# A change to a kernel

A Trainium2 kernel in Tile. Each change is traced through the code before it is run; then its result is given, and at the end why.

## The inputs

From the reference program:

~~~python
D_MODEL = 1024
BATCH = 1
SEQ = 256
DEPTH = 2
CHUNK = 64
MEM_LEN = 256
QBLOCK = 128
EPS = 1e-6
DIFF_HEADS = 4
DIFF_DK = 64
DIFF_DV = 2 * DIFF_DK
DIFF_SCALE = DIFF_DK ** -0.5
MLA_HEADS = 4
MLA_NOPE = 128
MLA_ROPE = 64
MLA_DV = 128
MLA_Q_LORA = 256
MLA_KV_LORA = 128
MLA_SCALE = (MLA_NOPE + MLA_ROPE) ** -0.5
ROPE_BASE = 10000.0
EVEN_SPLITS = (DIFF_HEADS * 2 * DIFF_DK, DIFF_HEADS * 2 * DIFF_DK, DIFF_HEADS * DIFF_DV, MLA_Q_LORA, MLA_KV_LORA, MLA_ROPE)
EVEN_IN = sum(EVEN_SPLITS)
EVEN_MIX = DIFF_HEADS * DIFF_DV + MLA_HEADS * MLA_DV
SB_HEADS = 16
SB_DH = 64
SB_WIDTH = SB_HEADS * SB_DH
SB_SCALE = SB_DH ** -0.5
XA_HEADS = 4
XA_DH = D_MODEL // XA_HEADS
D_FF = 4 * D_MODEL
N_EVEN = (DEPTH + 1) // 2
N_ODD = DEPTH // 2
kernel_name = 'chunk_causal_hybrid_diff_mla_stickbreak'
_drawn_inputs = setup_inputs
def setup_inputs(seed: int = 0) -> dict:
    key = jax.random.key(seed)
    ks = iter(jax.random.split(key, 40))
    def nrm(shape, scale):
        return jax.random.normal(next(ks), shape, jnp.float32) * scale
    def gain(shape):
        return 1.0 + nrm(shape, 0.02)
    L, E, O, D = DEPTH, N_EVEN, N_ODD, D_MODEL
    return {
        'x': nrm((BATCH, SEQ, D), 1.0),
        'mem': nrm((BATCH, MEM_LEN, D), 1.0),
        'ev_norm': gain((E, D)),
        'ev_w_in': nrm((E, D, EVEN_IN), D ** -0.5),
        'diff_lq1': nrm((E, DIFF_DK), 0.1),
        'diff_lk1': nrm((E, DIFF_DK), 0.1),
        'diff_lq2': nrm((E, DIFF_DK), 0.1),
        'diff_lk2': nrm((E, DIFF_DK), 0.1),
        'diff_subln': gain((E, DIFF_DV)),
        'mla_g_cq': gain((E, MLA_Q_LORA)),
        'mla_w_uq': nrm((E, MLA_Q_LORA, MLA_HEADS * (MLA_NOPE + MLA_ROPE)), MLA_Q_LORA ** -0.5),
        'mla_g_ckv': gain((E, MLA_KV_LORA)),
        'mla_w_ukv': nrm((E, MLA_KV_LORA, MLA_HEADS * (MLA_NOPE + MLA_DV)), MLA_KV_LORA ** -0.5),
        'ev_w_out': nrm((E, EVEN_MIX, D), EVEN_MIX ** -0.5),
        'od_norm': gain((O, D)),
        'sb_w_in': nrm((O, D, 3 * SB_WIDTH), D ** -0.5),
        'sb_w_out': nrm((O, SB_WIDTH, D), SB_WIDTH ** -0.5),
        'xa_norm': gain((L, D)),
        'xa_mem_norm': gain((L, D)),
        'xa_wq': nrm((L, D, D), D ** -0.5),
        'xa_wkv': nrm((L, D, 2 * D), D ** -0.5),
        'xa_wo': nrm((L, D, D), D ** -0.5),
        'mlp_norm': gain((L, D)),
        'mlp_w1': nrm((L, D, D_FF), D ** -0.5),
        'mlp_w2': nrm((L, D_FF, D), D_FF ** -0.5),
        'final_norm': gain((D,)),
    }
def setup_inputs(seed=0):
    import zlib
    import numpy as np
    out = dict(_drawn_inputs(seed))
    spreads = {}
    factors = {'ev_norm': 2.723,
     'diff_lk1': 3.028,
     'diff_lq2': 3.193,
     'diff_subln': 4.658,
     'mla_g_cq': 8.0,
     'mla_g_ckv': 8.0,
     'od_norm': 6.231,
     'xa_norm': 8.0,
     'xa_mem_norm': 8.0,
     'final_norm': 2.793}
    for name, (base, spread) in spreads.items():
        noise = np.random.default_rng([zlib.crc32(name.encode()), seed]).standard_normal(out[name].shape)
        drawn = base * np.exp(spread * noise) if base else spread * noise
        out[name] = __import__('jax').numpy.asarray(drawn.astype(out[name].dtype))
    for name, factor in factors.items():
        out[name] = (out[name] * factor).astype(out[name].dtype)
    return out
~~~

## The kernel

This version passes the check below. Parts that the changes do not touch are left out, as marked.

~~~python
from contextlib import ExitStack
import numpy as np
import concourse.bass as bass
import concourse.tile as tile
from concourse import mybir
from concourse._compat import with_exitstack
F32 = mybir.dt.float32
F32R = mybir.dt.float32r
AF = mybir.ActivationFunctionType
ALU = mybir.AluOpType
AX = mybir.AxisListType
P = 128
T = 256
D = 1024
KT = D // P
EPS = 1e-6
NEG = -1.0e30
LAMBDA_INIT = 0.8 - 0.6
MLA_SCALE = 192.0 ** -0.5
C_ID, C_PERM, C_ONE = 0, 128, 256
C_COS, C_SIN = 384, 640
C_ALIBI = 896
C_MLA = 1920
C_SB = 2176
C_SCAN = 2304
C_END = 2688
G_EV, G_XA, G_MLP, G_OD, G_FIN, G_MEM = 0, (8, 32), (16, 40), 24, 48, (56, 64)
G_SUB, G_CQ, G_CKV = 72, 73, 75
G_END = 76
class Split:
    def __init__(self, kb):
        self.hi = kb.act.tile([P, KT, T], F32R, name="act_hi", tag="act")
        self.lo = kb.act.tile([P, KT, T], F32R, name="act_lo", tag="act")
class Norm(Split):
    def __init__(self, kb, gain, sums=True):
        super().__init__(kb)
        self.kb, self.gain, self.sums, self.acc = kb, gain, sums, None
    def part(self, src, kt):
        nc = self.kb.nc
        g = self.kb.gains[:, self.gain + kt:self.gain + kt + 1]
        nc.scalar.activation(out=self.hi[:, kt, :], in_=src, func=AF.Copy, scale=g)
        nc.vector.scalar_tensor_tensor(out=self.lo[:, kt, :], in0=src, scalar=g,
                                       in1=self.hi[:, kt, :].bitcast(F32),
                                       op0=ALU.mult, op1=ALU.subtract)
        if self.sums:
            self.square(src)
    def square(self, src):
        kb = self.kb
        nc = kb.nc
        sq = kb.t1("sq")
        nc.scalar.activation(out=sq, in_=src, func=AF.Square)
        if self.acc is None:
            self.acc = sq
        else:
            nc.gpsimd.tensor_tensor(out=self.acc, in0=self.acc, in1=sq, op=ALU.add)
    def finish(self, nat=True, out=None):
        return self.kb.rsqrt_mean([self.acc], D, nat=nat, out=out)
class Builder:
    def __init__(self, ctx, tc, aps, out):
        self.tc, self.nc, self.aps, self.out = tc, tc.nc, aps, out
        pool = lambda name, bufs, **kw: ctx.enter_context(tc.tile_pool(name=name, bufs=bufs, **kw))
        self.const = pool("const", 1)
        self.raw = pool("raw", 4)
        self.whp = pool("whp", 4)
        self.wlp = pool("wlp", 4)
        self.act = pool("act", 10)
        self.k1 = pool("k1", 6)
        self.k2 = pool("k2", 10)
        self.k4 = pool("k4", 6)
        self.rt = pool("rt", 3)
        self.tiny = pool("tiny", 16)
        self.psum = pool("psum", 1, space=bass.MemoryType.PSUM)
        self.banks = dict(mm=3, sc=2, tr=1, po=1, sm=1)
    def t1(self, name):
        return self.k1.tile([P, T], F32, name=name, tag="k1")
    def t2(self, name, dt=F32):
        return self.k2.tile([P, 2, T], dt, name=name, tag="k2")
    def tn(self, name):
        return self.tiny.tile([P, 8], F32, name=name, tag="tiny")
    def ps(self, tag):
        return self.psum.tile([P, 512], F32, name="ps_" + tag, tag=tag, bufs=self.banks[tag])
    def ps2(self, tag):
        return self.ps(tag).rearrange("p (a b) -> p a b", a=2)
    def unit(self, name, i, width=1024):
        return self.unit_split(self.unit_load(name, i, width), 2)
    def unit_load(self, name, i, width=1024, parts=1):
        raw = self.raw.tile([P, 1024], F32, name="raw", tag="raw")[:, :width]
        w = width // parts
        for c in range(0, width, w):
            self.nc.sync.dma_start(out=raw[:, c:c + w], in_=self.aps[name][i][:, c:c + w])
        return raw
    def unit_split(self, raw, parts=1):
        nc = self.nc
        width = raw.shape[-1]
        wh = self.whp.tile([P, 1024], F32R, name="wh", tag="wh")[:, :width]
        wl = self.wlp.tile([P, 1024], F32R, name="wl", tag="wl")[:, :width]
        w = width // parts
        for c in range(0, width, w):
            s = slice(c, c + w)
            nc.scalar.copy(out=wh[:, s], in_=raw[:, s])
            nc.vector.tensor_tensor(out=wl[:, s], in0=raw[:, s], in1=wh[:, s].bitcast(F32),
                                    op=ALU.subtract)
        return wh, wl
    def passes(self, out, pairs, start=True, stop=True, pin=False, **kw):
        n = len(pairs)
        def mm(*args, **kws):
            ins = self.nc.tensor.matmul(*args, **kws)
            if pin:
                self.tc.keep_in_program_order(ins)
        for i, ((lh, ll), (rh, rl)) in enumerate(pairs):
            mm(out, lhsT=lh, rhs=rh, start=start and i == 0, stop=False, **kw)
            mm(out, lhsT=lh, rhs=rl, start=False, stop=False, **kw)
            mm(out, lhsT=ll, rhs=rh, start=False, stop=stop and i == n - 1, **kw)
    def split_into(self, hi, lo, src):
        self.nc.scalar.copy(out=hi, in_=src)
        self.nc.vector.tensor_tensor(out=lo, in0=src, in1=hi.bitcast(F32), op=ALU.subtract)
    def split2(self, name, src):
        hl = self.k4.tile([P, 4, T], F32R, name=name, tag="k4")
        self.split_into(hl[:, 0:2, :], hl[:, 2:4, :], src)
        return hl[:, 0:2, :], hl[:, 2:4, :]
    def rsqrt_mean(self, accs, n, w=T, nat=True, out=None):
        ps = self.ps("sm")
        for i, a in enumerate(accs):
            self.nc.tensor.matmul(ps[:, 0:w], lhsT=self.ones, rhs=a, start=i == 0,
                                  stop=i == len(accs) - 1)
        return self.rsqrt_of(ps, n, w, nat, out)
    def rsqrt_of(self, ps, n, w=T, nat=False, out=None):
        nc = self.nc
        if out is not None:
            r = out
        elif w == T:
            r = self.rt.tile([P, 258], F32, name="r", tag="rt")
        else:
            r = self.k2.tile([P, 512], F32, name="r", tag="k2")
        ms = self.k2.tile([P, 512], F32, name="ms", tag="k2")[:, :w]
        y = self.k2.tile([P, 512], F32, name="y", tag="k2")[:, :w]
        nc.scalar.activation(out=y, in_=ps[:, 0:w], func=AF.Ln, scale=1.0 / n, bias=self.eps)
        nc.vector.tensor_scalar(out=ms, in0=ps[:, 0:w], scalar1=1.0 / n, scalar2=EPS,
                                op0=ALU.mult, op1=ALU.add)
        nc.scalar.activation(out=y, in_=y, func=AF.Exp, scale=-0.5)
        nc.vector.tensor_tensor(out=ms, in0=ms, in1=y, op=ALU.mult)
        nc.vector.scalar_tensor_tensor(out=ms, in0=ms, scalar=-0.5, in1=y, op0=ALU.mult, op1=ALU.mult)
        nc.vector.scalar_tensor_tensor(out=r[:, 0:w], in0=ms, scalar=1.5, in1=y, op0=ALU.add,
                                       op1=ALU.mult)
        if nat:
            pt = self.ps("sm")
            for tt in range(2):
                nc.tensor.transpose(out=pt[:, tt * P:(tt + 1) * P], in_=r[:, tt * P:(tt + 1) * P],
                                    identity=self.ident)
            nc.vector.tensor_copy(out=r[:, T:T + 2], in_=pt[:, 0:T:P])
        return r
    def bc2(self, r):
        return r[:, None, 0:T].broadcast_to([P, 2, T])
    def proj_t(self, units, n, ps, i):
        wh, wl = units
        self.passes(ps[:, i, :], [((wh[:, kt * P:(kt + 1) * P], wl[:, kt * P:(kt + 1) * P]),
                                   (n.hi[:, kt, :], n.lo[:, kt, :])) for kt in range(KT)])
    def proj_pair(self, name, i, n):
        ps = self.ps2("mm")
        for k in range(2):
            self.proj_t(self.unit(name, i + k), n, ps, k)
        return ps
    def proj_nat(self, name, i, n):
        ps = self.ps2("mm")
        halves = [self.unit(name, i), self.unit(name, i + 1)]
        for tt in range(2):
            pairs = []
            for kt in range(KT):
                wh, wl = halves[kt // 4]
                s = slice((kt % 4) * T, (kt % 4 + 1) * T)
                ts = slice(tt * P, (tt + 1) * P)
                pairs.append(((n.hi[:, kt, ts], n.lo[:, kt, ts]), (wh[:, s], wl[:, s])))
            self.passes(ps[:, tt, :], pairs)
        return ps
    def evac_nat(self, dst, ps, r):
        for tt in range(2):
            self.nc.scalar.activation(out=dst[:, tt, :], in_=ps[:, tt, :], func=AF.Copy,
                                      scale=r[:, T + tt:T + tt + 1])
    def out_proj(self, name, o, nxt):
        for nt in range(KT):
            u = self.unit(name, nt)
            ps = self.ps2("mm")
            self.proj_t(u, o, ps, 0)
            h = self.hT[:, nt, :]
            self.nc.vector.tensor_tensor(out=h, in0=ps[:, 0, :], in1=h, op=ALU.add)
            nxt.part(h, nt)
    def mem_start(self, l):
        raws = []
        for i in range(2):
            m = self.raw.tile([P, 1024], F32, name="raw", tag="raw")
            self.nc.sync.dma_start(out=m, in_=self.aps["memT"][i])
            raws.append(m)
        n = self.mem_norm[l] = Norm(self, G_MEM[l], sums=l == 0)
        for kt in range(KT):
            n.part(raws[kt // 4][:, (kt % 4) * T:(kt % 4 + 1) * T], kt)
        if l == 0:
            self.rm = self.const.tile([P, 258], F32, name="rm")
            n.finish(out=self.rm)
        self.kT[l] = self.act.tile([P, KT, T], F32, name="kT", tag="act")
        self.vN[l] = self.act.tile([P, 2, D], F32, name="vN", tag="act")
        self.kv_todo[l] = list(range(8))
    def fill(self, l, count):
        nc = self.nc
        for _ in range(count):
            if not self.kv_todo[l]:
                return
            i = self.kv_todo[l].pop(0)
            n = self.mem_norm[l]
            if i < 4:
                ps = self.proj_pair("xkv%d" % l, 2 * i, n)
                nc.vector.tensor_tensor(out=self.kT[l][:, 2 * i:2 * i + 2, :], in0=ps,
                                        in1=self.bc2(self.rm), op=ALU.mult)
            else:
                ps = self.proj_nat("xkv%d" % l, 2 * i, n)
                c = (i - 4) * T
                self.evac_nat(self.vN[l][:, :, c:c + T], ps, self.rm)
    def transposes(self, p2):
        nc = self.nc
        pT = self.k4.tile([P, 2, 384], F32, name="pT", tag="k4")
        for hh in range(2):
            ps = self.ps("tr")
            for b in range(3):
                nc.tensor.transpose(out=ps[:, b * P:(b + 1) * P], in_=p2[:, hh, b * P:(b + 1) * P],
                                    identity=self.ident)
            nc.scalar.copy(out=pT[:, hh, :], in_=ps[:, 0:384])
        return pT
    def pv(self, out, pT, v0, v1):
        nc = self.nc
        nc.tensor.matmul(out, lhsT=v0, rhs=pT[:, 0:T], start=True, stop=False)
        nc.tensor.matmul(out[:, P:T], lhsT=v1, rhs=pT[:, T:384], start=False, stop=True)
    def softmax_rows(self, ps, tabs, scale, normalise):
        nc = self.nc
        lg = self.k4.tile([P, 2, 384], F32, name="lg", tag="k4")
# ... lines 234 to 250 left out
        if normalise:
            for hh in range(2):
                for tt, (a, b) in enumerate(seg):
                    c = 2 * hh + tt
                    nc.vector.tensor_scalar(out=lg[:, hh, a:b], in0=lg[:, hh, a:b],
                                            scalar1=inv[:, c:c + 1], scalar2=None, op0=ALU.mult)
        return lg, inv
    def scores(self, parts):
        ps = self.ps("sc")
        n = len(parts)
        for tt, (a, b, s) in enumerate(((0, 128, 128), (128, 384, 256))):
            for i, (q, k) in enumerate(parts):
                self.nc.tensor.matmul(ps[:, a:b], lhsT=q[:, tt * P:(tt + 1) * P], rhs=k[:, 0:s],
                                      start=i == 0, stop=i == n - 1)
        return ps
    def rope(self, dst, x, w):
        nc = self.nc
        ps = self.ps2("sm")
        nc.tensor.matmul(ps[:, 0:w, :], lhsT=self.perm, rhs=x[:, 0:w, :], start=True, stop=True)
        z = self.t2("rope_z")
        cos = self.cos[:, None, :].broadcast_to([P, w, T])
        sin = self.sin[:, None, :].broadcast_to([P, w, T])
        nc.vector.tensor_tensor(out=z[:, 0:w, :], in0=ps[:, 0:w, :], in1=sin, op=ALU.mult)
        nc.vector.tensor_tensor(out=x[:, 0:w, :], in0=x[:, 0:w, :], in1=cos, op=ALU.mult)
        for rows in dst:
            rs = slice(*rows[0])
            nc.vector.tensor_tensor(out=rows[1], in0=x[rs, 0:w, :], in1=z[rs, 0:w, :], op=ALU.add)
    def mixer0(self, n, nxt, first):
# ... lines 279 to 287 left out
        nc.vector.tensor_tensor(out=ckr, in0=ps_kv, in1=self.bc2(r), op=ALU.mult)
        def latent(x, w, gain):
            hi, lo = self.t2("lat_hi", F32R), self.t2("lat_lo", F32R)
            sq = self.t2("lat_sq")
            nc.scalar.activation(out=sq[:, 0:w, :], in_=x[:, 0:w, :], func=AF.Square)
            for i in range(w):
                g = self.gains[:, gain + i:gain + i + 1]
                nc.scalar.activation(out=hi[:, i, :], in_=x[:, i, :], func=AF.Copy, scale=g)
                nc.vector.scalar_tensor_tensor(out=lo[:, i, :], in0=x[:, i, :], scalar=g,
                                               in1=hi[:, i, :].bitcast(F32),
                                               op0=ALU.mult, op1=ALU.subtract)
            return hi, lo, self.rsqrt_mean([sq[:, i, :] for i in range(w)], P * w, nat=w == 1)
        ch, cl, r_ckv = latent(ckr, 1, G_CKV)
        qh, ql, r_cq = latent(cq, 2, G_CQ)
        def diff_proj(pr):
            ps = self.proj_nat("w_in0", 4 + 6 * pr, n)
            av = self.t2("av")
            self.evac_nat(av, ps, r)
            ps = self.proj_pair("w_in0", 6 + 6 * pr, n)
            q = self.t2("dq")
            nc.vector.scalar_tensor_tensor(out=q, in0=ps, scalar=0.125, in1=self.bc2(r),
                                           op0=ALU.mult, op1=ALU.mult)
            ps = self.proj_pair("w_in0", 8 + 6 * pr, n)
            k = self.t2("dk")
            nc.vector.tensor_tensor(out=k, in0=ps, in1=self.bc2(r), op=ALU.mult)
            return q, k, av
# ... lines 314 to 316 left out
        qk = self.act.tile([P, KT, T], F32, name="mla_qk", tag="act")
        qn, kn = qk[:, 0:4, :], qk[:, 4:8, :]
        qv = self.act.tile([P, KT, T], F32, name="mla_qv", tag="act")
# ... lines 320 to 327 left out
        for tt in range(2):
            ps = self.ps("mm")
# ... lines 330 to 345 left out
        ps = self.ps2("mm")
# ... lines 347 to 362 left out
        def mla_pair(pr):
            ps = [self.scores([(qn[:, h, :], kn[:, h, :]), (qr[:, h, :], kr)])
                  for h in (2 * pr, 2 * pr + 1)]
            p2, _ = self.softmax_rows(ps, (self.mla_mask, self.mla_mask), MLA_SCALE, True)
            pT = self.transposes(p2)
            po = self.ps2("po")
            for hh in range(2):
                c = slice((2 * pr + hh) * P, (2 * pr + hh + 1) * P)
                self.pv(po[:, hh, :], pT[:, hh, :], vb[:, 0, c], vb[:, 1, c])
            k = 4 + 2 * pr
            self.split_into(oh[:, k:k + 2, :], ol[:, k:k + 2, :], po)
        def diff_pair(pr, q, k, av):
            pd = self.k4.tile([P, 2, 384], F32, name="pd", tag="k4")
            for hd in range(2):
                h = 2 * pr + hd
                ps = [self.scores([(q[rs, hd, :], k[rs, hd, :])])
                      for rs in (slice(0, 64), slice(64, 128))]
                tab = self.alibi[:, h * T:(h + 1) * T]
                e, inv = self.softmax_rows(ps, (tab, tab), 1.0, False)
                c2 = self.tn("c2")
                nc.vector.tensor_scalar(out=c2[:, 0:2], in0=inv[:, 2:4], scalar1=self.neglam,
# ... lines 384 to 390 left out
            pT = self.transposes(pd)
            po = self.ps2("po")
            for hd in range(2):
                c = slice(hd * P, (hd + 1) * P)
                self.pv(po[:, hd, :], pT[:, hd, :], av[:, 0, c], av[:, 1, c])
            o = self.t2("do")
            nc.scalar.copy(out=o, in_=po)
            sq = self.t2("dsq")
            nc.scalar.activation(out=sq, in_=po, func=AF.Square)
            rs = self.rsqrt_mean([sq.rearrange("p a b -> p (a b)")], P, w=512, nat=False)
            nc.vector.scalar_tensor_tensor(out=o, in0=o, scalar=self.gsub,
                                           in1=rs.rearrange("p (a b) -> p a b", a=2),
                                           op0=ALU.mult, op1=ALU.mult)
            self.split_into(oh[:, 2 * pr:2 * pr + 2, :], ol[:, 2 * pr:2 * pr + 2, :], o)
        diff_pair(0, *d0)
        mla_pair(0)
        diff_pair(1, *d1)
        mla_pair(1)
        self.fill(0, 8)
        self.out_proj("w_out0", o_all, nxt)
    def mixer1(self, n, nxt):
        nc = self.nc
        o = Split(self)
        r = None
        for g in range(4):
            if r is None:
                r = n.finish()
            ps = self.proj_pair("w_in1", 6 * g, n)
            q = self.t2("sq_q")
            nc.vector.tensor_tensor(out=q, in0=ps, in1=self.bc2(r), op=ALU.mult)
            ps = self.proj_pair("w_in1", 6 * g + 2, n)
            k = self.t2("sq_k")
            nc.vector.tensor_tensor(out=k, in0=ps, in1=self.bc2(r), op=ALU.mult)
            ps = self.proj_nat("w_in1", 6 * g + 4, n)
            v = self.t2("sq_v")
            self.evac_nat(v, ps, r)
            for pp in range(2):
                ps = [self.ps("sc") for _ in range(2)]
                for tt, (a, b, s) in enumerate(((0, 128, 128), (128, 384, 256))):
                    for hh in range(2):
                        rs = slice(64 * hh, 64 * hh + 64)
                        nc.tensor.matmul(ps[hh][:, a:b], lhsT=q[rs, pp, tt * P:(tt + 1) * P],
                                         rhs=k[rs, pp, 0:s], start=True, stop=True)
                beta = self.k4.tile([P, 2, 384], F32, name="beta", tag="k4")
                keep = self.k4.tile([P, 2, 384], F32, name="keep", tag="k4")
                sfx = self.k4.tile([P, 2, 384], F32, name="sfx", tag="k4")
                for hh in range(2):
                    z, bt, kp, c = ps[hh][:, 0:384], beta[:, hh, :], keep[:, hh, :], sfx[:, hh, :]
                    diag = z.rearrange("p (b c) -> p b c", b=3)[:, 0::2, :]
                    nc.vector.tensor_tensor(out=diag, in0=diag, op=ALU.add,
                                            in1=self.sb_mask[:, None, :].broadcast_to([P, 2, P]))
                    nc.scalar.activation(out=kp, in_=z, func=AF.Sigmoid, scale=-0.125)
                    nc.scalar.activation(out=bt, in_=z, func=AF.Sigmoid, scale=0.125)
                    nc.vector.tensor_tensor_scan(out=c[:, ::-1], data0=kp[:, ::-1], data1=self.scan1,
                                                 initial=1.0, op0=ALU.mult, op1=ALU.add)
                    for a, b in ((0, 127), (128, 383)):
                        nc.vector.tensor_tensor(out=bt[:, a:b], in0=bt[:, a:b], in1=c[:, a + 1:b + 1],
                                                op=ALU.mult)
                        nc.gpsimd.memset(bt[:, b:b + 1], 0.0)
                pT = self.transposes(beta)
                po = self.ps("po")[:, 0:T]
                for blk, (a, b, t0) in enumerate(((0, 256, 0), (256, 384, 128))):
                    for hh in range(2):
                        rs = slice(64 * hh, 64 * hh + 64)
                        cs = slice((2 * pp + hh) * 64, (2 * pp + hh) * 64 + 64)
                        nc.tensor.matmul(po[rs, t0:T], lhsT=v[:, blk, cs], rhs=pT[:, hh, a:b],
                                         start=blk == 0, stop=blk == 1)
                kt = 2 * g + pp
                self.split_into(o.hi[:, kt, :], o.lo[:, kt, :], po)
        self.tc.keep_in_program_order(
            nc.scalar.preload_act_table_set("natural_log_exp_and_others"))
        self.fill(1, 2)
        self.out_proj("w_out1", o, nxt)
    def cross(self, l, n, nxt, fills):
        nc = self.nc
        o = Split(self)
        kT, vN = self.kT[l], self.vN[l]
        sc = self.tn("sc")
        r = n.finish()
        nc.vector.tensor_scalar(out=sc[:, 0:2], in0=r[:, T:T + 2], scalar1=1.0 / 16.0, scalar2=None,
                                op0=ALU.mult)
        for h in range(4):
            hs = slice(2 * h, 2 * h + 2)
            kh, kl = self.t2("xkh", F32R), self.t2("xkl", F32R)
            self.split_into(kh, kl, kT[:, hs, :])
            pq = self.proj_pair("wq%d" % l, 2 * h, n)
            qh, ql = self.t2("xqh", F32R), self.t2("xql", F32R)
            self.split_into(qh, ql, pq)
            z = self.ps2("sc")
            for tt in range(2):
                ts = slice(tt * P, (tt + 1) * P)
                self.passes(z[:, tt, :], [((qh[:, i, ts], ql[:, i, ts]), (kh[:, i, :], kl[:, i, :]))
                                          for i in range(2)])
            self.fill(1, fills[h])
            vh, vl = self.split2("xv", vN[:, :, h * T:(h + 1) * T])
            nm, sums, inv = self.tn("nm"), self.tn("sums"), self.tn("inv")
            nc.vector.tensor_reduce(out=nm[:, 0:2], in_=z, axis=AX.X, op=ALU.max, negate=True)
            nc.vector.tensor_tensor(out=nm[:, 0:2], in0=nm[:, 0:2], in1=sc[:, 0:2], op=ALU.mult)
            e = self.t2("xe")
            for tt in range(2):
                nc.scalar.activation(out=e[:, tt, :], in_=z[:, tt, :], func=AF.Exp,
                                     bias=nm[:, tt:tt + 1], scale=sc[:, tt:tt + 1],
                                     accum_out=sums[:, tt:tt + 1])
            nc.vector.reciprocal(out=inv[:, 0:2], in_=sums[:, 0:2])
            for tt in range(2):
                nc.vector.tensor_scalar(out=e[:, tt, :], in0=e[:, tt, :], scalar1=inv[:, tt:tt + 1],
                                        scalar2=None, op0=ALU.mult)
            pst = self.ps2("tr")
            for mb in range(2):
                for tt in range(2):
                    nc.tensor.transpose(out=pst[:, mb, tt * P:(tt + 1) * P],
                                        in_=e[:, tt, mb * P:(mb + 1) * P], identity=self.ident)
            ph, pl = self.split2("xp", pst)
            po = self.ps2("po")
            for i in range(2):
                c = slice(i * P, (i + 1) * P)
                self.passes(po[:, i, :], [((vh[:, mb, c], vl[:, mb, c]), (ph[:, mb, :], pl[:, mb, :]))
                                          for mb in range(2)])
            self.split_into(o.hi[:, hs, :], o.lo[:, hs, :], po)
        self.out_proj("wo%d" % l, o, nxt)
    def mlp_hidden(self, l, j, n, r):
        nc = self.nc
        ps = self.proj_pair("w1_%d" % l, 2 * j, n)
        m = self.t2("m")
        nc.vector.scalar_tensor_tensor(out=m, in0=ps, scalar=0.0, in1=self.bc2(r),
                                       op0=ALU.max, op1=ALU.mult)
        fh, fl = self.t2("fh", F32R), self.t2("fl", F32R)
        nc.scalar.activation(out=fh, in_=m, func=AF.Square)
        nc.vector.tensor_tensor(out=m, in0=m, in1=m, op=ALU.mult)
        nc.vector.tensor_tensor(out=fl, in0=m, in1=fh.bitcast(F32), op=ALU.subtract)
        return fh, fl
    def mlp(self, l, n, nxt):
        nc = self.nc
        accs = None
        fs = []
        TAIL = 2
        def w2_part(j, u, nts):
            wh, wl = u
            fh, fl = fs[j // 2]
            i = j % 2
            for nt in nts:
                s = slice(nt * P, (nt + 1) * P)
                out = accs[nt // 2][:, nt % 2, :]
                self.passes(out, [((wh[:, s], wl[:, s]), (fh[:, i, :], fl[:, i, :]))],
                            start=j == 0 and nt % 2 == 0, stop=j == 31, skip_group_check=True)
        r = None
        tail = []
        for j in range(17):
            if j < 16:
                if r is None:
                    r = n.finish(nat=False)
                fs.append(self.mlp_hidden(l, j, n, r))
            if j == 0:
                continue
            if accs is None:
                accs = [self.ps2(tag) for tag in ("sc", "sc", "tr", "po")]
            for k in (2 * j - 2, 2 * j - 1):
                u = self.unit("w2_%d" % l, k)
                if k < 32 - TAIL:
                    w2_part(k, u, range(8))
                else:
                    tail.append((k, u))
        for pr in range(4):
            for k, u in tail:
                w2_part(k, u, (2 * pr, 2 * pr + 1))
            for i in range(2):
                h = self.hT[:, 2 * pr + i, :]
                nc.vector.tensor_tensor(out=h, in0=accs[pr][:, i, :], in1=h,
                                        op=ALU.add)
                nxt.part(h, 2 * pr + i)
    def mlp_last(self, l, n):
        nc = self.nc
        TAIL = 3
        hn = self.act.tile([P, 2, D], F32, name="hn", tag="act")
        yn = self.act.tile([P, 2, D], F32, name="yn", tag="act")
        gf = self.act.tile([P, KT, T], F32, name="gf", tag="act").rearrange("p a b -> p (a b)")[:, 0:D]
        nc.sync.dma_start(out=gf, in_=self.aps["gfin"].broadcast_to([P, D]))
        fs, tail, accs = [], [], None
        pieces = [(0, 0, 512), (0, 512, 1024), (1, 0, 512), (1, 512, 768), (1, 768, 1024)]
        def w2_part(j, u, p, pin=False):
            tt, a, b = p
            wh, wl = u
            fh, fl = fs[j // 2]
            ts = slice(tt * P, (tt + 1) * P)
            s = slice(a, b)
            self.passes(accs[pieces.index(p)][:, 0:b - a], [((fh[:, j % 2, ts], fl[:, j % 2, ts]), (wh[:, s], wl[:, s]))],
                        start=j == 0, stop=j == 31, pin=pin)
        r = None
        for j in range(17):
            if j < 16:
                if r is None:
                    r = n.finish(nat=False)
                fs.append(self.mlp_hidden(l, j, n, r))
            if j == 0:
                continue
            if accs is None:
                accs = [self.ps(tag) for tag in ("sc", "sc", "tr", "po", "sm")]
            for k in (2 * j - 2, 2 * j - 1):
                u = self.unit("w2_%d" % l, k)
                if k < 32 - TAIL:
                    for p in pieces:
                        w2_part(k, u, p)
                else:
                    tail.append((k, u))
            if 4 <= j < 8:
                tt, c = (j - 4) // 2, j % 2
                pt = self.ps("mm")
                for i in range(4):
                    nc.tensor.transpose(out=pt[:, i * P:(i + 1) * P],
                                        in_=self.hT[:, 4 * c + i, tt * P:(tt + 1) * P],
                                        identity=self.ident)
                nc.scalar.copy(out=hn[:, tt, c * 512:(c + 1) * 512], in_=pt)
        sums = [self.tn("fin") for _ in range(2)]
        nc.gpsimd.tensor_scalar(out=gf, in0=gf, scalar1=-0.5, scalar2=0.0, op0=ALU.mult, op1=ALU.add)
        def gather(p, i, eng):
            tt, a, b = p
            for k, u in tail:
                w2_part(k, u, p, pin=True)
            h = hn[:, tt, a:b]
            nc.vector.tensor_tensor(out=h, in0=accs[pieces.index(p)][:, 0:b - a], in1=h, op=ALU.add)
            sq = self.k2.tile([P, 512], F32, name="sqf", tag="k2")
            nc.scalar.activation(out=sq[:, 0:b - a], in_=h, func=AF.Square,
                                 accum_out=sums[tt][:, i:i + 1])
            eng.tensor_tensor(out=yn[:, tt, a:b], in0=h, in1=gf[:, a:b], op=ALU.mult)
        def partial(tt, n):
            t = sums[tt]
            for i in range(1, n - 1):
                nc.vector.tensor_tensor(out=t[:, 0:1], in0=t[:, 0:1], in1=t[:, i:i + 1], op=ALU.add)
            nc.vector.tensor_scalar(out=t[:, 5:6], in0=t[:, 0:1], scalar1=1.0 / D, scalar2=EPS,
                                    op0=ALU.mult, op1=ALU.add)
        def rstd(tt, n):
            t = sums[tt]
            last, ms, e, y = t[:, n - 1:n], t[:, 4:5], t[:, 5:6], t[:, 6:7]
            nc.scalar.activation(out=y, in_=last, func=AF.Ln, scale=1.0 / D, bias=e)
            nc.vector.tensor_scalar(out=ms, in0=last, scalar1=1.0 / D, scalar2=e,
                                    op0=ALU.mult, op1=ALU.add)
            nc.scalar.activation(out=y, in_=y, func=AF.Exp, scale=-0.5)
            nc.vector.scalar_tensor_tensor(out=ms, in0=y, scalar=y, in1=ms, op0=ALU.mult,
                                           op1=ALU.mult)
            nc.vector.scalar_tensor_tensor(out=y, in0=ms, scalar=-3.0, in1=y, op0=ALU.add,
                                           op1=ALU.mult)
        def store(tt):
            r = sums[tt][:, 6:7]
            for c in range(2):
# ... lines 635 to 637 left out
                elif tt == 0:
                    nc.gpsimd.tensor_scalar(out=y, in0=y, scalar1=r, scalar2=0.0, op0=ALU.mult,
                                            op1=ALU.add)
                else:
                    nc.scalar.activation(out=y, in_=y, func=AF.Copy, scale=r)
                dma = nc.scalar if (tt, c) == (1, 1) else nc.sync
                dma.dma_start(out=self.out[tt * P:(tt + 1) * P, c * 512:(c + 1) * 512], in_=y)
        gather(pieces[0], 0, nc.gpsimd)
# ... lines 646 to 655 left out
    def late_constants(self):
        nc = self.nc
        self.load_c(C_COS, C_END)
        lqk = self.const.tile([P, 4, 64], F32, name="lqk")
        nc.sync.dma_start(out=lqk, in_=self.aps["lam"])
        lam = self.const.tile([P, 4], F32, name="lam")
# ... lines 662 to 664 left out
        nc.scalar.activation(out=lam[:, 0:2], in_=lam[:, 0:2], func=AF.Exp)
        nc.vector.tensor_tensor(out=lam[:, 2:3], in0=lam[:, 0:1], in1=lam[:, 1:2], op=ALU.subtract)
        nc.vector.tensor_scalar(out=lam[:, 2:3], in0=lam[:, 2:3], scalar1=LAMBDA_INIT, scalar2=-1.0,
                                op0=ALU.add, op1=ALU.mult)
        self.neglam = lam[:, 2:3]
        gsub = self.const.tile([P, 1], F32, name="gsub")
# ... lines 671 to 673 left out
    def build(self):
        nc = self.nc
        self.kT, self.vN, self.kv_todo, self.mem_norm = {}, {}, {}, {}
        self.hT = self.const.tile([P, KT, T], F32, name="hT")
        self.gains = self.const.tile([P, G_END], F32, name="gains")
        nc.scalar.preload_act_table_set("natural_log_exp_and_others")
        self.eps = self.const.tile([P, 1], F32, name="eps")
        nc.vector.memset(self.eps, EPS)
        nc.sync.dma_start(out=self.gains, in_=self.aps["gains"])
        zero = self.const.tile([P, 512], mybir.dt.bfloat16, name="zero")
        nc.vector.memset(zero, 0.0)
        warm = self.ps("sm")
        for _ in range(10):
            nc.tensor.matmul(warm, lhsT=zero[:, 0:P], rhs=zero, start=True, stop=True)
        load_x = lambda i: nc.sync.dma_start(out=self.hT[:, 2 * i:2 * i + 2, :], in_=self.aps["xT"][i])
        cst = self.const.tile([P, C_END], F32, name="cst")
        load_c = lambda a, b: nc.sync.dma_start(out=cst[:, a:b], in_=self.aps["cst"][:, a:b])
        col = lambda a, w: cst[:, a:a + w]
        self.ident, self.perm, self.ones = col(C_ID, P), col(C_PERM, P), col(C_ONE, P)
        self.cos, self.sin = col(C_COS, T), col(C_SIN, T)
        self.alibi, self.mla_mask = col(C_ALIBI, 4 * T), col(C_MLA, T)
        self.sb_mask, self.scan1 = col(C_SB, P), col(C_SCAN, 384)
        load_x(0)
        w0 = self.unit_load("w_in0", 0, 1024, 2)
        load_x(1)
        load_x(2)
        load_x(3)
        w1 = self.unit_load("w_in0", 1, 1024, 2)
        self.load_c = load_c
        load_c(0, C_COS)
        n = Norm(self, G_EV, sums=False)
        first = []
        for kt in range(KT):
            h = self.hT[:, kt, :]
            n.part(h, kt)
            sq = self.t1("sq")
            nc.gpsimd.tensor_tensor(out=sq, in0=h, in1=h, op=ALU.mult)
            if kt == 0:
                n.acc = sq
            else:
                nc.gpsimd.tensor_tensor(out=n.acc, in0=n.acc, in1=sq, op=ALU.add)
            if kt == 1:
                first.append(self.unit_split(w0, 2))
        first.append(self.unit_split(w1, 2))
        xa = Norm(self, G_XA[0])
        self.mixer0(n, xa, first)
        self.mem_start(1)
        ml = Norm(self, G_MLP[0])
        self.cross(0, xa, ml, (0,1,1,2))
        od = Norm(self, G_OD)
        self.mlp(0, ml, od)
        xa = Norm(self, G_XA[1])
        self.mixer1(od, xa)
        ml = Norm(self, G_MLP[1])
        self.cross(1, xa, ml, (0,0,1,1))
        self.mlp_last(1, ml)
@with_exitstack
def trunk_kernel(ctx: ExitStack, tc: tile.TileContext, aps, out):
    Builder(ctx, tc, aps, out).build()
def _kt_by_cols(w, cols):
    k, n = w.shape
    a = w.reshape(k // P, P, n // cols, cols).transpose(2, 1, 0, 3)
    return np.ascontiguousarray(a).reshape(n // cols, P, (k // P) * cols)
def _t_units(w):
    return _kt_by_cols(w, P)
def _nat_units(w):
    n = w.shape[1]
    a = w.reshape(2, 4, P, n // T, T).transpose(3, 0, 2, 1, 4)
    return np.ascontiguousarray(a).reshape(n // T * 2, P, 1024)
def _row_units(w):
    return np.ascontiguousarray(w).reshape(w.shape[0] // P, P, w.shape[1])
def _constants():
    c = np.zeros((P, C_END), np.float32)
# ... lines 747 to 770 left out
    c[:, C_SCAN:C_SCAN + 384] = last[::-1]
    return c
def _layout(x, mem, ev_norm, ev_w_in, diff_lq1, diff_lk1, diff_lq2, diff_lk2, diff_subln, mla_g_cq,
            mla_w_uq, mla_g_ckv, mla_w_ukv, ev_w_out, od_norm, sb_w_in, sb_w_out, xa_norm,
# ... lines 775 to 791 left out
    for pr in range(2):
        s = slice(pr * T, (pr + 1) * T)
        parts += [_nat_units(av[:, s]), _t_units(aq[:, s]), _t_units(ak[:, s])]
    a["w_in0"] = np.concatenate(parts, 0)
# ... lines 796 to 804 left out
    for g in range(4):
        s = slice(g * T, (g + 1) * T)
        parts += [_t_units(w[:, 0:1024][:, s]), _t_units(w[:, 1024:2048][:, s]),
                  _nat_units(w[:, 2048:3072][:, s])]
    a["w_in1"] = np.concatenate(parts, 0)
    a["w_out1"] = _t_units(sb_w_out[0])
    for l in range(2):
        a["wq%d" % l] = _t_units(xa_wq[l])
        a["xkv%d" % l] = np.concatenate([_t_units(xa_wkv[l][:, :D]), _nat_units(xa_wkv[l][:, D:])], 0)
        a["wo%d" % l] = _t_units(xa_wo[l])
        a["w1_%d" % l] = _t_units(mlp_w1[l])
        a["w2_%d" % l] = _row_units(mlp_w2[l])
    return {k: np.ascontiguousarray(v) for k, v in a.items()}
def kernel(**inputs):
    import concourse.bacc as bacc
# ... lines 820 to 823 left out
    for name, a in host.items():
        arrays["in_" + name] = a
        aps[name] = nc.dram_tensor("in_" + name, a.shape, mybir.dt.from_np(a.dtype),
                                   kind="ExternalInput").ap()
    out = nc.dram_tensor("out", (T, D), F32, kind="ExternalOutput").ap()
# ... lines 829 to 833 left out
~~~

## The check

Each version is built for the chip and then run in the instruction-level simulator with its race detector on. The run must end, and the outputs must be finite and agree with the reference within bounds. A version can fail by a data race, a semaphore race, a deadlock, NaN or inf, wrong values, a read of memory that it has not written, or a refusal by the build. The simulator fills memory that was never written with NaN and refuses most reads of bytes that still belong to an earlier tile. Tile gives a tile its slot at its first write; tiles of one tag take their slots in the order in which the code first writes them, while other ready work may be reordered; a deadlock over slots is found when the kernel is built.

## Change 1, to the kernel above

~~~diff
--- before.py
+++ after.py
@@ -54,6 +54,8 @@
         else:
             nc.gpsimd.tensor_tensor(out=self.acc, in0=self.acc, in1=sq, op=ALU.add)
     def finish(self, nat=True, out=None):
+        if self.gain in (G_XA[0],G_XA[1],G_MLP[0],G_MLP[1],G_OD):
+            return self.kb.rsqrt_split(self.acc, nat, out)
         return self.kb.rsqrt_mean([self.acc], D, nat=nat, out=out)
 class Builder:
     def __init__(self, ctx, tc, aps, out):
@@ -118,6 +120,16 @@
         hl = self.k4.tile([P, 4, T], F32R, name=name, tag="k4")
         self.split_into(hl[:, 0:2, :], hl[:, 2:4, :], src)
         return hl[:, 0:2, :], hl[:, 2:4, :]
+    def rsqrt_split(self, acc, nat=True, out=None):
+        ps = self.ps("sm")
+        hl = self.k2.tile([P, 2, T], F32R, name="acc_hl", tag="k2")
+        self.nc.scalar.copy(out=hl[:, 0, :], in_=acc)
+        self.nc.vector.tensor_tensor(out=hl[:, 1, :], in0=acc, in1=hl[:, 0, :].bitcast(F32),
+                                     op=ALU.subtract)
+        for i in range(2):
+            self.nc.tensor.matmul(ps[:, 0:T], lhsT=self.ones_r, rhs=hl[:, i, :], start=i == 0,
+                                  stop=i == 1)
+        return self.rsqrt_of(ps, D, T, nat, out)
     def rsqrt_mean(self, accs, n, w=T, nat=True, out=None):
         ps = self.ps("sm")
         for i, a in enumerate(accs):
@@ -459,7 +471,7 @@
                 self.split_into(o.hi[:, kt, :], o.lo[:, kt, :], po)
         self.tc.keep_in_program_order(
             nc.scalar.preload_act_table_set("natural_log_exp_and_others"))
-        self.fill(1, 2)
+        self.fill(1, 3)
         self.out_proj("w_out1", o, nxt)
     def cross(self, l, n, nxt, fills):
         nc = self.nc
@@ -701,6 +713,8 @@
         w1 = self.unit_load("w_in0", 1, 1024, 2)
         self.load_c = load_c
         load_c(0, C_COS)
+        self.ones_r = self.const.tile([P, P], F32R, name="ones_r")
+        nc.scalar.copy(out=self.ones_r, in_=self.ones)
         n = Norm(self, G_EV, sums=False)
         first = []
         for kt in range(KT):
@@ -719,13 +733,13 @@
         self.mixer0(n, xa, first)
         self.mem_start(1)
         ml = Norm(self, G_MLP[0])
-        self.cross(0, xa, ml, (0,1,1,2))
+        self.cross(0, xa, ml, (0, 0, 1, 2))
         od = Norm(self, G_OD)
         self.mlp(0, ml, od)
         xa = Norm(self, G_XA[1])
         self.mixer1(od, xa)
         ml = Norm(self, G_MLP[1])
-        self.cross(1, xa, ml, (0,0,1,1))
+        self.cross(1, xa, ml, (0, 0, 1, 1))
         self.mlp_last(1, ml)
 @with_exitstack
 def trunk_kernel(ctx: ExitStack, tc: tile.TileContext, aps, out):
~~~

### Trace

1. The hunks, in order.
- `Norm.finish`: gains 8, 32, 16, 40 and 24 now go to `rsqrt_split`. Gains 0, 56 and 64 keep `rsqrt_mean`.
- New `rsqrt_split`: one PSUM tile of tag `sm` (1 bank), one F32R tile `acc_hl` [128, 2, 256] of tag `k2` (10 slots), two matmuls, then `rsqrt_of`.
- `mixer1`: `fill(1, 2)` becomes `fill(1, 3)`.
- `build`: new const tile `ones_r` [128, 128] F32R, copied by ScalarE from `self.ones`.
- `cross(0)`: fills (0,1,1,2) become (0,0,1,2). The `cross(1)` edit changes spaces only.

2. Which norms reach the new path? `G_XA` is (8, 32), `G_MLP` is (16, 40) and `G_OD` is 24. The printed callers are `cross` (8 and 32), `mlp` (16), `mixer1` (24) and `mlp_last` (40). All five norms are built with `sums=True`, so `square` has set `self.acc` to a `k1` tile after eight parts. `mem_start(0)` has gain 56 and passes `out=self.rm`, so it stays on the old path. No `None` accumulator arrives at the new method.

3. Operands of the new instructions. `self.nc.scalar.copy(out=hl[:, 0, :], in_=acc)` takes SBUF [128,256] F32 and writes F32R, the form that `split_into` uses. The subtraction has two SBUF inputs, `acc` and `hl[:, 0, :].bitcast(F32)`, both starting at partition 0, so the quadrant hazard for two-input VectorE operations does not arise. The matmul has K=128, stationary [128,128] F32R and moving [128,256] F32R, with both operands of one dtype. Its output is `ps[:, 0:T]`, 1024 bytes in one 2 KiB bank. `proj_t` already issues F32R matmuls of this same size. The operands are legal.

4. PSUM flags. Trip i=0 has `start=True, stop=False`; i=1 has `start=False, stop=True`. The Trainium skill states that the first matmul with the flag clears the written bits of its bank and quadrants, and that a later matmul without it adds where the bit is set. Could another group open in that bank between the two? Tag `sm` has one bank and Tile gives it to one live tile, so only this `ps` is there. The columns 0:256 that `rsqrt_of` reads are all written. With `nat=True`, `pt = self.ps("sm")` is first written after the two readers of `ps` (the Ln activation and `tensor_scalar`) are done; neither depends on `pt`. That is the same shape as in `rsqrt_mean`.

5. Argument order. The call `rsqrt_of(ps, D, T, nat, out)` meets `def rsqrt_of(self, ps, n, w=T, nat=False, out=None)`: n=1024, w=256. So `r` comes from `rt`, 258 columns wide, and columns 256:258 are written only for `nat=True`. `cross` and `mixer1` call `finish()` with the default True and read `r[:, T:T + 2]` or the same columns in `evac_nat`. `mlp` and `mlp_last` pass `nat=False` and read only `bc2(r)`, columns 0:256.

6. Values. The old product was ones × acc in F32. The new one is ones × hi + ones × lo, with lo = acc − hi rounded to F32R. The ones are exact after rounding if they are 1.0; `_constants` is partly left out, but the name and `scale=1.0 / n` in `rsqrt_of` fit only 1.0. What is dropped is the rounding of a residual already far below acc, the same error as one operand of `passes` has, and there the low×low product is dropped too. The squares are positive, so the sum has no cancellation. The Trainium skill does not give the mantissa width of F32R, but the projections rest on this same split. The error is no larger than theirs.

7. Is `ones_r` written before use, from valid bytes? `load_c(0, C_COS)` brings columns 0:384 of `cst`, which include `C_ONE` 256:384. `nc.scalar.copy(out=self.ones_r, in_=self.ones)` follows it in the code, and Tile orders the copy after the DMA. The first reader is `n.finish()` in `cross(0)`. The copy on the in-order ScalarE queue waits for a load that waits on no ScalarE result, so no cycle forms there.

8. SBUF space, in bytes per partition. `raw`, `whp`, `wlp`: 3 × 16384 = 49152. `act`: 10 × 8192 = 81920. `k1`: 6144. `k2`: 20480. `k4`: 6 × 4096 = 24576. `rt`: 3 × 1056 = 3168. `tiny`: 512. Together 185952. Printed consts: `hT` 8192, `gains` 320, `eps` 32, `zero` 1024, `cst` 10752, `rm` 1056, `lqk` 1024, `lam` 32, `gsub` 32, together 22464. The old printed sum is 208416, and with `ones_r` (512) it is 208928. Against about 208 KiB there remain about 3,900. Parts of `late_constants` and `mixer0` are left out, so a hidden const tile cannot be excluded; it would have to fall in a narrow window to make these 512 bytes decisive. No printed line does that.

9. Can the extra `k2` tile close a slot cycle? In `cross`, `acc_hl` is followed by `ms` and `y`, then head 0's `xkh`, `xkl`, `xqh`, `xql` and `xe`. `acc_hl` is released by its two matmuls, which need only `ones_r`, `acc` and the `sm` bank. In `mlp` at j=0 it comes before `m`, `fh`, `fl`. In `mixer1` it comes before `sq_q`, `sq_k`, `sq_v`. At each site the older `k2` tiles have their last readers earlier in the code, and no old tile waits on something after `acc_hl`. For `mlp_last`, the `sm` accumulator is first written at j=1, after `finish(nat=False)` is complete. The `acc` tile in `k1` gains a second reader but is released before any later norm's squares need it.

10. Fill counts. `kv_todo[1]` is 0..7. `cross(0)` trips: h=0 none, h=1 none, h=2 item 0, h=3 items 1 and 2. `mixer1` then takes 3, 4, 5. `cross(1)`: h=0 and h=1 none, h=2 item 6, h=3 item 7. Total 3 + 3 + 2 = 8, as before (4 + 2 + 2). Does each head find its data? Head h reads `kT[:, 2h:2h+2]` from item h, and items 0..3 are done before `cross(1)`. Head h reads `vN` columns h·256 from item 4+h: items 4 and 5 come from `mixer1`, item 6 is filled in trip h=2 before `split2("xv", ...)`, and item 7 in trip 3. No unwritten read occurs.

11. `act` slots with the moved fills. `kT[1]` is now first written at h=2 of `cross(0)` instead of h=1, still after `o` (written at the end of h=0) and before `ml`. Live then: `xa` 2, `kT[0]`, `vN[0]`, `o` 2, memory norm 2, `kT[1]`: 9 of 10. `vN[1]` is first written by item 4 in `mixer1`, as before, after `o` and before the next `xa`. Live there: `od` 2, `o` 2, memory norm 2, `kT[1]`, `vN[1]`: 8; `xa` makes 10. The first-write order of the tag is the same, and the memory norm still ends at item 7. For `cross(1)`, `o` takes over slots of `od` or the old `o`, both finished. No cycle.

12. Neighbours of the moved item 3 in `mixer1`. It uses `mm` (3 banks), two weight units and a VectorE evacuation with `self.rm`, which lives in const. The preload before it is pinned, and the item adds only ScalarE copies, which the Trainium skill lists as present in every table set. The split's copy in `finish` is harmless in the same way.

13. Weighing. No step left a fault open. The riskiest new access is the two-matmul F32R sum in the single `sm` bank, closed by `start=i == 0` / `stop=i == 1` over columns that one tile owns; next is the fill shift, closed by the count 3 + 3 + 2 with items 0..5 ready before `cross(1)`. What doubt remains lies in unseen const allocations and numeric bounds. The forecast is that the version passes.

Verdict before the run: it passes the check (chance of passing: 91 in 100).

### Result

The version passed the check.

## Why change 1 passed

A near version read memory that it had not written, or went out of bounds:

~~~text
RuntimeError: Attempt to read data for sbuf tensor vN_2078 (id: 268) accessed memory that's potentially conflicting with
  - act_hi_2081 (line 32, id: 271)
~~~

From that version to this one (the hunks that bear on the fault; 7 others are left out):

~~~diff
--- before.py
+++ after.py
@@ -486,5 +472,5 @@
         self.tc.keep_in_program_order(
             nc.scalar.preload_act_table_set("natural_log_exp_and_others"))
-        self.fill(1, 2)
+        self.fill(1, 3)
         self.out_proj("w_out1", o, nxt)
     def cross(self, l, n, nxt, fills):
@@ -511,4 +494,6 @@
                 self.passes(z[:, tt, :], [((qh[:, i, ts], ql[:, i, ts]), (kh[:, i, :], kl[:, i, :]))
                                           for i in range(2)])
+            self.fill(1, fills[h])
+            vh, vl = self.split2("xv", vN[:, :, h * T:(h + 1) * T])
             nm, sums, inv = self.tn("nm"), self.tn("sums"), self.tn("inv")
             nc.vector.tensor_reduce(out=nm[:, 0:2], in_=z, axis=AX.X, op=ALU.max, negate=True)
@@ -523,15 +508,10 @@
                 nc.vector.tensor_scalar(out=e[:, tt, :], in0=e[:, tt, :], scalar1=inv[:, tt:tt + 1],
                                         scalar2=None, op0=ALU.mult)
-            return e
-        def turn(h, e):
             pst = self.ps2("tr")
             for mb in range(2):
                 for tt in range(2):
-                    self.pinned(nc.tensor.transpose(
-                        out=pst[:, mb, tt * P:(tt + 1) * P], in_=e[:, tt, mb * P:(mb + 1) * P],
-                        identity=self.ident))
-            return self.split2("xv", vN[:, :, h * T:(h + 1) * T]), self.split2("xp", pst)
-        def values(h, v, p):
-            (vh, vl), (ph, pl) = v, p
+                    nc.tensor.transpose(out=pst[:, mb, tt * P:(tt + 1) * P],
+                                        in_=e[:, tt, mb * P:(mb + 1) * P], identity=self.ident)
+            ph, pl = self.split2("xp", pst)
             po = self.ps2("po")
             for i in range(2):
@@ -539,28 +519,6 @@
                 self.passes(po[:, i, :], [((vh[:, mb, c], vl[:, mb, c]), (ph[:, mb, :], pl[:, mb, :]))
                                           for mb in range(2)])
-            self.split_into(o.hi[:, 2 * h:2 * h + 2, :], o.lo[:, 2 * h:2 * h + 2, :], po)
-        wo = "wo%d" % l
-        qk = queries(0)
-        self.fill(1, fills[4])
-        e = probs(*qk)
-        self.pin = True
-        p = None
-        for h in range(1, 4):
-            qk = queries(h)
-            turned = turn(h - 1, e)
-            if p is not None:
-                values(h - 2, *p)
-            p = turned
-            self.fill(1, fills[h - 1])
-            e = probs(*qk)
-        self.fill(1, fills[3])
-        values(2, *p)
-        p = turn(3, e)
-        begun = [self.out_begin(wo, 0, o, 6)]
-        values(3, *p)
-        begun.append(self.out_begin(wo, 1, o, 6))
-        begun.append(self.out_begin(wo, 2, o, 6))
-        self.pin = False
-        self.out_proj(wo, o, nxt, begun)
+            self.split_into(o.hi[:, hs, :], o.lo[:, hs, :], po)
+        self.out_proj("wo%d" % l, o, nxt)
     def mlp_hidden(self, l, j, n, r):
         nc = self.nc
@@ -777,5 +734,5 @@
         self.mem_start(1)
         ml = Norm(self, G_MLP[0])
-        self.cross(0, xa, ml, (0, 0, 0, 2, 1))
+        self.cross(0, xa, ml, (0, 0, 1, 2))
         od = Norm(self, G_OD)
         self.mlp(0, ml, od)
@@ -783,5 +740,5 @@
         self.mixer1(od, xa)
         ml = Norm(self, G_MLP[1])
-        self.cross(1, xa, ml, (0, 0, 0, 2, 1))
+        self.cross(1, xa, ml, (0, 0, 1, 1))
         self.mlp_last(1, ml)
 @with_exitstack
~~~

The easiest place to break is the shifted fill schedule. `fill` pops items 0 to 7 of `kv_todo[1]`; items 4 to 7 write the four 256-column blocks of `vN[1]`, and head h of `cross(1)` reads block h. Now `cross(0)` takes 3 items (0,0,1,2), `fill(1, 3)` takes 3 and `cross(1)` takes 2. Items 0 to 5 precede `cross(1)`. Within it, `self.fill(1, fills[h])` stands before `self.split2("xv", vN[...])`, so item 6 comes at h=2 and item 7 at h=3, each just before its read.

The near version had 3, then `fill(1, 2)`, so items 0 to 4 were done. In its `cross(1)`, `fills[4]` gave item 5, the three loop fills gave none, and items 6 and 7 came at `self.fill(1, fills[3])` after the loop. `turn(2, e)`, called in trip h=3, had already read columns 512:768, which item 6 writes. The message names `vN_2078` against `act_hi_2081`, a tile of the same tag; likely those bytes still belonged to that earlier tile. The rule, such a read needs an earlier write of those bytes by the tile that is read, is the check's and shows in the message.

The F32R sum holds because both matmuls share one `sm` tile, with `start=i == 0`.

The trace in hindsight. The forecast was right. Step 10 decided it: it recounted 3 + 3 + 2 = 8 and placed each item before its head's read, which is the property that the near version lost. The pass settles the doubt in step 8 about unseen const tiles in the about 3,900 bytes left and, for the simulator, the numeric doubt in step 6 about the F32R split of the sums. Step 6 rested on the left-out `_constants` for the value 1.0, and step 8 on the left-out parts of `late_constants` and `mixer0`. Behaviour on a chip is not run.

To carry over. When work that fills a tile in pieces is moved between phases, number the pieces over all phases and check that each piece is written, in code order, before the line that reads its columns; a correct total is not enough.
